# A change to a kernel

A Trainium2 kernel in Tile. Each change is traced through the code before it is run; then its result is given, and at the end why.

## The inputs

From the reference program:

~~~python
D_MODEL = 2048
BATCH = 1
SEQ = 256
DEPTH = 2
N_MIXERS = 3
ROPE_THETA = 500000.0
ROPE_FRACTION = 4
Q_BLOCK = 128
NORM_EPS = 1e-6
ADA_CHUNKS = 6
FFN_HIDDEN = -(-8 * D_MODEL // (3 * 256)) * 256
DA_HEADS = D_MODEL // 128
DA_QK_DIM = 64
DA_V_DIM = 2 * DA_QK_DIM
DA_Q_COLS = DA_HEADS * 2 * DA_QK_DIM
DA_IN = 2 * DA_Q_COLS + DA_HEADS * DA_V_DIM
SSD_INNER = 2 * D_MODEL
SSD_HEAD_DIM = 64
SSD_HEADS = SSD_INNER // SSD_HEAD_DIM
SSD_GROUPS = 8
SSD_HPG = SSD_HEADS // SSD_GROUPS
SSD_STATE = 128
SSD_CONV = 4
SSD_CHUNK = 128
SSD_CONV_DIM = SSD_INNER + 2 * SSD_GROUPS * SSD_STATE
SSD_IN = SSD_INNER + SSD_CONV_DIM + SSD_HEADS
SA_HEADS = D_MODEL // 128
SA_KV_HEADS = 4
SA_HEAD_DIM = 128
SA_REP = SA_HEADS // SA_KV_HEADS
IDX_HEADS = 16
IDX_DIM = 64
TOPK_MAX = 256
SA_IN = SA_HEADS * SA_HEAD_DIM + 2 * SA_KV_HEADS * SA_HEAD_DIM + IDX_HEADS * IDX_DIM + IDX_DIM + IDX_HEADS
kernel_name = 'hybrid_diffattn_ssd_dsa_block'
~~~

The reference program's inputs, by name, type and shape:

~~~text
x: float32 [1, 256, 2048]
c: float32 [1, 2048]
positions: int32 [1, 256]
norm1_g: float32 [2, 2048]
norm2_g: float32 [2, 2048]
ada_w: float32 [2, 2048, 12288]
ada_b: float32 [2, 12288]
ffn_w_gate_up: float32 [2, 2048, 11264]
ffn_w_down: float32 [2, 5632, 2048]
da_w_in: float32 [1, 2048, 6144]
da_w_out: float32 [1, 2048, 2048]
da_q_norm_g: float32 [1, 64]
da_k_norm_g: float32 [1, 64]
da_lambda_q1: float32 [1, 64]
da_lambda_k1: float32 [1, 64]
da_lambda_q2: float32 [1, 64]
da_lambda_k2: float32 [1, 64]
da_subln_g: float32 [1, 128]
ssd_w_in: float32 [1, 2048, 10304]
ssd_conv_w: float32 [1, 4, 6144]
ssd_conv_b: float32 [1, 6144]
ssd_dt_bias: float32 [1, 64]
ssd_a_log: float32 [1, 64]
ssd_d_skip: float32 [1, 64]
ssd_norm_g: float32 [1, 4096]
ssd_w_out: float32 [1, 4096, 2048]
sa_w_in: float32 [0, 2048, 4176]
sa_w_out: float32 [0, 2048, 2048]
sa_q_norm_g: float32 [0, 128]
sa_k_norm_g: float32 [0, 128]
sa_idx_k_norm_g: float32 [0, 64]
~~~

## The kernel

This version passes the check below. Parts that the changes do not touch are left out, as marked.

~~~python
import math
from collections import deque
from contextlib import ExitStack
import concourse.bass as bass
import concourse.tile as tile
from concourse import mybir
from concourse.bass_isa import ReduceOp
from concourse.masks import make_identity
from concourse._compat import with_exitstack
F32 = mybir.dt.float32
F32R = mybir.dt.float32r
BF16 = mybir.dt.bfloat16
# ... lines 13 to 16 left out
PSUM = bass.MemoryType.PSUM
D = 2048
T = 256
F = 5632
EPS = 1e-6
NEG = -1.0e30
INV_FREQ = [1.0, 0.1939227432012558, 0.03760603070259094, 0.007292664609849453,
            0.0014142135623842478, 0.00027424818836152554, 5.3182957344688475e-05,
            1.0313385246263351e-05]
LAMBDA_INIT = 0.8 - 0.6 * math.exp(-0.3 * 0)
# ... lines 27 to 33 stand in the diff
    "da_w_in": [(c, 512) for c in range(0, 6144, 512)],
    "da_w_out": [(c, 512) for c in range(0, 2048, 512)],
    "ffn_w_gate_up": [(c, 512) for c in range(0, 11264, 512)],
    "ffn_w_down": [(c, 512) for c in range(0, 2048, 512)],
    "ssd_w_in": [(c, 512) for c in range(0, 8704, 512)] + [(8704, 384), (9088, 384), (9472, 384), (9856, 448)],
    "ssd_w_out": [(c, 512) for c in range(0, 2048, 512)],
}
GRANULES = [(0, 256), (256, 256), (512, 512), (1024, 512), (1536, 512)]
LAG = 2
class Laid:
    def __init__(self, ap, name, rows, layer=0):
        self.ap, self.pieces = ap, PIECES[name]
        self.at, n = {}, 0
        for col, w in self.pieces:
            self.at[col] = n, w
# ... lines 49 to 51 left out
    def unit(self, row, col, n):
        at, w = self.at[col]
        assert w == n and row % 256 == 0
        return bass.AP(tensor=self.ap.tensor, offset=self.ap.offset + self.base + row * self.width + 256 * at,
                       ap=[[2 * n, 128], [1, 2 * n]])
def lay(w, name):
    import numpy as np
    parts = []
    for m in w:
        blocks = [m[:, c:c + n].reshape(-1, 2, 128, n).transpose(0, 2, 1, 3).reshape(m.shape[0] // 256, -1)
                  for c, n in PIECES[name]]
        parts.append(np.concatenate(blocks, axis=1).reshape(-1))
    return np.ascontiguousarray(np.concatenate(parts)[None, :])
# ... lines 65 to 73 stand in the diff
    c1 = math.floor(r * 512.0) / 512.0
    r -= c1
    c2 = math.floor(r * 2.0 ** 21) / 2.0 ** 21
    r -= c2
    c3 = math.floor(r * 2.0 ** 33) / 2.0 ** 33
    return c1, c2, c3, r - c3
@with_exitstack
def block_kernel(ctx: ExitStack, tc: tile.TileContext, x, c, positions, norm1_g, norm2_g, ada_w, ada_b,
                 ada_m,
# ... lines 83 to 85 left out
    ffn_gu, ffn_dn, da_in, da_out, ssd_in, ssd_out = (
        [Laid(ap, name, rows, layer) for layer in range(2)]
        for ap, name, rows in ((ffn_gu, "ffn_w_gate_up", D), (ffn_dn, "ffn_w_down", F), (da_in, "da_w_in", D),
                               (da_out, "da_w_out", D), (ssd_in, "ssd_w_in", D), (ssd_out, "ssd_w_out", 2 * D)))
    pe, act, dve, pool, sp = nc.tensor, nc.scalar, nc.vector, nc.gpsimd, nc.sync
# ... lines 91 to 107 left out
    const = ctx.enter_context(tc.tile_pool(name="const", bufs=1))
    rawp = ctx.enter_context(tc.tile_pool(name="rawp", bufs=RAW_BUFS))
    wp = ctx.enter_context(tc.tile_pool(name="wp", bufs=W_BUFS))
    actp = ctx.enter_context(tc.tile_pool(name="actp", bufs=4))
    rowp = ctx.enter_context(tc.tile_pool(name="rowp", bufs=1))
    t2 = ctx.enter_context(tc.tile_pool(name="t2", bufs=4))
    sm = ctx.enter_context(tc.tile_pool(name="sm", bufs=16))
    psum = ctx.enter_context(tc.tile_pool(name="psum", bufs=4, space=PSUM))
    ctx.enter_context(tc.manual_schedule())
    def bank(tag):
        return psum.tile([128, 512], F32, tag=tag, name=tag, bufs={"mm": 4, "wk": 3, "po": 1}[tag])
    def tmp(name="tmp"):
# ... lines 120 to 125 stand in the diff
    lagging = []
    waiting = {"u": 0}
    limit = {"u": W_BUFS}
    jobs = deque()
    ripe = deque()
    ada = {"rate": 0.0, "acc": 0.0}
    free = {"wk": 3, "po": 1, "epi": EPI, "e0": 3, "e1": 1, "on": 1}
# ... lines 133 to 136 left out
    def give(what, n=1):
        free[what] += n
    active = []
    pending = deque()
    def start(gen):
        if next(gen, StopIteration) is not StopIteration:
            active.append(gen)
        return gen
    gap = {"n": 0}
    hurry = []
    def step_all():
        for g in list(active):
            if next(g, StopIteration) is StopIteration:
                active.remove(g)
        gap["n"] -= 1
        if pending and gap["n"] <= 0 and pending[0][0]():
            _, g, n = pending.popleft()
            gap["n"] = n
            if next(g, StopIteration) is not StopIteration:
                active.append(g)
    def room():
        if not ada.get("metered"):
            return True
        if max(load["dve"] + 1200.0 * len(ripe), load["dma"]) > load["pe"] + ada["metered"]:
# ... lines 161 to 163 left out
    def tick():
# ... lines 165 to 172 left out
        ada["acc"] = min(ada["acc"] + ada["rate"], 4.0)
        for k in ("dve", "dma"):
            load[k] = max(load[k], load["pe"] - 4000.0)
        while ada["acc"] >= 1.0 and jobs and room():
            jobs.popleft()()
            ada["acc"] -= 1.0
        if not jobs:
            ada["acc"] = 0.0
        step_all()
# ... lines 182 to 188 left out
    def flush_steps():
        while active or pending:
            step_all()
    def step_until(gen):
        while gen in active:
            step_all()
# ... lines 195 to 209 left out
    def call(fn):
        fifo.append(("c", fn))
    def split_unit(w, row, col, n, p=wp):
        raw = rawp.tile([128, 2, 512], F32, tag="raw", name="raw")
        load["dma"] += 1270.0
        sp.dma_start(raw.rearrange("p a n -> p (a n)")[:, :2 * n], w.unit(row, col, n))
        raw = raw.rearrange("p a n -> p (a n)")[:, :2 * n].rearrange("p (a n) -> p a n", n=n)
        wh = p.tile([128, 2, 512], F32R, tag="wh", name="wh", bufs=W_BUFS)
        wl = p.tile([128, 2, 512], F32R, tag="wl", name="wl", bufs=W_BUFS)
        act.copy(wh[:, :, :n], raw)
        low_parts()
        lagging.append(lambda: dve.tensor_tensor(wl[:, :, :n], raw, wh[:, :, :n].bitcast(F32),
# ... lines 222 to 226 left out
    def push_unit(w, row, col, n, mm):
# ... lines 228 to 231 left out
        fifo.append(("u", lambda: mm(u)))
    def load_raw(ap):
        raw = rawp.tile([128, 2, 512], F32, tag="raw", name="raw").rearrange("p a n -> p (a n)")
        sp.dma_start(raw, ap)
        return raw
    def push_raw(ap, fn):
        while len(stream) > 3:
            stream.popleft()[1]()
        raw = load_raw(ap)
        stream.append([LAG, lambda: fn(raw)])
    def products(ps, hl, half, w, n, first, last):
        h, l = hl
        wh, wl = w
        for a in range(2):
            k = 2 * half + a
            pe.matmul(ps[:, :n], h[:, k, :], wh[:, a, :n], start=first and a == 0, stop=False)
            pe.matmul(ps[:, :n], h[:, k, :], wl[:, a, :n], start=False, stop=False)
            pe.matmul(ps[:, :n], l[:, k, :], wh[:, a, :n], start=False, stop=last and a == 1)
    def feature_products(bk, hl, half, w, n, first, last):
        h, l = hl
        wh, wl = w
        for a in range(2):
            k = 2 * half + a
            for v, m in ((wh, h), (wh, l), (wl, h)):
                for f in range(n // 128):
                    o = (f % 2) * 256
                    pe.matmul(bk()[f // 2][:, o:o + 256], v[:, a, f * 128:(f + 1) * 128],
                              m[:, k, :], start=first and a == 0 and v is wh and m is h and f % 2 == 0,
                              stop=last and a == 1 and v is wl, skip_group_check=True)
    class Banks:
        def __init__(self, tags=("mm", "mm")):
            self.tags = tags
            self.b = None
        def __call__(self):
            if self.b is None:
                self.b = [bank(t) for t in self.tags]
            return self.b
    tail = []
    def push_features(bk, hq, w, row, col, n, first, last):
        def run(u, half):
            feature_products(bk, hq(), half, u, n, first and half == 0, last and half == 1)
        for half in range(2):
            push_unit(w, row + half * 256, col, n, lambda u, half=half: run(u, half))
    def push_k4(bk, hq, w, row, col, n, first, last, keep=False, between=None):
        def run(u, half):
            def block(b):
                products(bk()[b], hq()[b], half, u, n, first and half == 0, last and half == 1)
            if keep:
                tail.append(block)
                return 0
            for b in range(2):
                block(b)
                if hurry and b == 0:
                    step_all()
# ... lines 286 to 297 left out
    def split_act(parts):
        h, l = act_tiles()
        for at, src in parts:
            act.copy(at(h), src)
            dve.tensor_tensor(at(l), src, at(h).bitcast(F32), op=ALU.subtract)
        return blocks((h, l))
    ident = const.tile([128, 128], F32, name="ident")
    make_identity(nc, ident)
    class Columns:
        def __init__(self, groups, st, queue):
            self.groups = groups
            self.st = st
            for i, (_, aps) in enumerate(groups):
                r = 0
                for a in aps:
                    queue.dma_start(self.st[r:r + a.shape[0], i, :], a)
                    r += a.shape[0]
        def finish(self, i):
            t = self.groups[i][0]
            n = t.shape[1]
            ps = bank("wk")
            pe.transpose(ps[:, :n], self.st[:n, i, :], ident[:n, :n])
            dve.tensor_copy(t, ps[:, :n])
    gcols = const.tile([128, 65], F32, name="gcols")
    bias_cols = [const.tile([128, 64], F32, name=f"bias{l}") for l in range(2)]
    bias_rows = ada_b.rearrange("l (v k p) -> l v k p", v=6, p=128)
    crows = rowp.tile([16, 128], F32, tag="acc", name="crows", bufs=2)
    sp.dma_start(crows, c.rearrange("o (k p) -> (o k) p", p=128))
    cols0 = Columns([
                     (gcols, [norm1_g.rearrange("l (k p) -> (l k) p", p=128),
                              norm2_g.rearrange("l (k p) -> (l k) p", p=128), subln_g]),
                     (bias_cols[0], [bias_rows[0, v:v + 2].rearrange("v k p -> (v k) p") for v in (0, 3)]),
                     (bias_cols[1], [bias_rows[1, v:v + 2].rearrange("v k p -> (v k) p") for v in (0, 3)])],
                    actp.tile([128, 8, 128], F32, tag="ah", name="stage"), act)
    xt = [const.tile([128, D], F32, name=f"x_{b}") for b in range(2)]
    xq = [[xt[b][:, q * 512:(q + 1) * 512] for q in range(4)] for b in range(2)]
    ones = const.tile([128, 1], F32, name="ones")
    pool.memset(ones, 1.0)
    neghalf = const.tile([128, 16], F32, name="neghalf")
    pool.memset(neghalf, -0.5)
    c32 = const.tile([128, 1], F32, name="c32")
    pool.memset(c32, 1.0 / 32.0)
    n1c = [gcols[:, 0:16], gcols[:, 16:32]]
    n2c = [gcols[:, 32:48], gcols[:, 48:64]]
    b_cols = {(l, v): bias_cols[l][:, 16 * i:16 * i + 16] for l in range(2) for i, v in enumerate((0, 1, 3, 4))}
    subc = const.tile([128, 1], F32, name="subc")
    def rstd_of(ss, n, count, name, out=None):
        v = small(n, name) if out is None else out
        pool.tensor_scalar(v, ss, 1.0 / count, EPS, op0=ALU.mult, op1=ALU.add)
        pool.tensor_tensor(v, v, neghalf[:, :n], op=ALU.pow)
        return v
    ssq = [[const.tile([128, 4], F32, name=f"ssq_{l}_{b}") for b in range(2)] for l in range(2)]
# ... lines 350 to 353 left out
    def ada_job(layer, vec, finish, gate=False):
        st = {}
        last = 16 if gate else 15
        def unit(hf, k):
            def run():
                col = vec * D + hf * 1024
                raw = rawp.tile([128, 2, 512], F32, tag="raw", name="raw")
                rv = raw.rearrange("p a n -> p (a n)")
                load["dma"] += 1270.0
                if k == 16:
                    sp.dma_start(rv, bcast(ada_b[layer, col:col + 1024], 1024))
                else:
                    sp.dma_start(rv, ada_w[layer, k * 128:(k + 1) * 128, col:col + 1024])
                def use():
                    if k == 0:
                        st["acc"] = rowp.tile([128, 1024], F32, tag="acc", name="acc", bufs=2)
                        dve.tensor_scalar(st["acc"], rv, cT[:, 0:1], None, op0=ALU.mult)
                    else:
                        acc = st["acc"]
                        dve.scalar_tensor_tensor(acc, rv, 1.0 / 128.0 if k == 16 else cT[:, k:k + 1], acc,
                                                 op0=ALU.mult, op1=ALU.add)
                    if k == last:
                        acc = st["acc"]
                        ripe.append([1, lambda: finish(acc, hf)])
                ripe.append([RIPE, use])
            return run
        for hf in range(2):
            for k in range(last + 1):
                jobs.append(unit(hf, k))
    sums = tc.dram_tile([2, 8, 128], F32, name="sums")
    def to_cols(acc, finish, hf):
        def steps():
            if ada.get("by_pool"):
                row = rowp.tile([128, D], F32, tag="gate", name="row")
                for i in range(2):
                    o = slice(i * 512, i * 512 + 512)
                    pool.partition_all_reduce(row[:, o], acc[:, o], 128, ReduceOp.add)
                pool.dma_start(sums[hf].rearrange("k p -> (k p)")[None, :], row[0:1, 0:1024])
                t = tmp("sums")[:8, :128]
                pool.dma_start(t, sums[hf])
                for _ in range(10):
                    yield
                yield from take("wk")
                ps = bank("wk")
                pe.transpose(ps[:, :8], t, ident[:8, :8])
                yield
                finish(ps[:, :8])
                give("wk")
                return
            yield from take("wk")
            ps = bank("wk")
            for k in range(8):
                pe.matmul(ps[:, k:k + 1], acc[:, k * 128:(k + 1) * 128], ones, start=True, stop=True)
            yield
            finish(ps[:, :8])
            give("wk")
        active.append(steps())
    def fin_shift(key, bias):
        t = mods["T", key] = const.tile([128, 16], F32, name=f"sh{key}")
        def f(acc, hf):
            sl = slice(8 * hf, 8 * hf + 8)
            to_cols(acc, lambda ps: dve.tensor_tensor(t[:, sl], ps, bias[:, sl], op=ALU.add), hf)
        return f
    def fin_scale(key, bias, g):
        t = mods["S", key] = const.tile([128, 16], F32, name=f"sc{key}")
        def f(acc, hf):
            sl = slice(8 * hf, 8 * hf + 8)
            def finish(ps):
                dve.tensor_tensor(t[:, sl], ps, bias[:, sl], op=ALU.add)
                dve.scalar_tensor_tensor(t[:, sl], t[:, sl], 1.0, g[:, sl], op0=ALU.add, op1=ALU.mult)
            to_cols(acc, finish, hf)
        return f
    def fin_gate(key):
        def f(acc, hf):
            if hf == 0:
                mods["G", key] = rowp.tile([128, D], F32, tag="gate", name="gate")
# ... lines 430 to 434 left out
    class Norm:
# ... lines 436 to 439 left out
        def rstd(self, b):
            s = small(1, "ssum")
            dve.tensor_reduce(s, ssq[self.par][b], axis=AX.X, op=ALU.add)
            self.r[b] = rstd_of(s, 1, D, "rstd")
# ... lines 444 to 450 left out
        def transposes(self, b, q, xn, tag="wk"):
            ps = bank(tag)
# ... lines 453 to 455 left out
        def finish(self, b, q, on_act=False, later=False):
            ps = self.ps.pop((b, q))
            hm = tmp("hm")
            if q not in self.whole:
                self.whole[q] = act_tiles()
                self.h[q] = blocks(self.whole[q])
            h, l = self.h[q][b]
            hm3 = hm.rearrange("p (k t) -> p k t", k=4)
            for a in range(2):
                for i in (2 * a, 2 * a + 1):
                    k = 4 * q + i
                    o, p = hm3[:, i, :], ps[:, i * 128:(i + 1) * 128]
                    if on_act:
                        act.activation(o, p, AF.Identity, bias=self.Tm[:, k:k + 1], scale=self.S[:, k:k + 1])
                    else:
                        dve.tensor_scalar(o, p, self.S[:, k:k + 1], self.Tm[:, k:k + 1],
                                          op0=ALU.mult, op1=ALU.add)
            for a in range(2):
                k2 = slice(2 * a, 2 * a + 2)
                act.copy(h[:, k2, :], hm3[:, k2, :])
            def low():
                for a in range(2):
                    k2 = slice(2 * a, 2 * a + 2)
                    dve.tensor_tensor(l[:, k2, :], hm3[:, k2, :], h[:, k2, :].bitcast(F32), op=ALU.subtract)
            if later:
                return low
            low()
# ... lines 483 to 487 left out
        def push(self, w, col, n, bk, features=False, after=None):
            for q in range(4):
                self.push_q(q, w, col, n, bk, features)
                if after and q == 1:
                    call(after)
    def ahead_unit(end, i):
        w, col, n = end["next"]
        end.setdefault("xs", []).append(split_unit(w, i * 256, col, n, end["xp"]))
    def cross(end, norm, w, col, n, bk, leave):
        resid, xs = end["resid"], end["xs"]
        def first(b, q, halves=(0, 1)):
# ... lines 499 to 513 left out
        norm.finish(0, 0)
        low = norm.finish(0, 1, True, True)
# ... lines 516 to 524 left out
        first(0, 0)
        first(0, 1, (0,))
# ... lines 527 to 529 left out
        first(0, 1, (1,))
        norm.finish(1, 0)
        low = norm.finish(1, 1, True, True)
        low2 = norm.finish(0, 2, False, True)
# ... lines 534 to 538 left out
        first(1, 0)
        first(1, 1, (0,))
        norm.transposes(1, 2, xn2)
        first(1, 1, (1,))
        leave()
        norm.finish(1, 2, True)
# ... lines 545 to 547 left out
        norm.finish(0, 3)
        low_parts()
        norm.finish(1, 3, True)
    def residual(ps, b, ch, gate, par, final=False):
        t = tmp("res")
        dve.tensor_tensor(t, ps, gate[:, ch * 512:(ch + 1) * 512], op=ALU.mult)
        dve.tensor_tensor(xq[b][ch], xq[b][ch], t, op=ALU.add)
        if final:
            q = sp if ch == 3 else pool
# ... lines 557 to 559 left out
    def residuals(bk, ch, key, par, final=False, blocks=(0, 1)):
# ... lines 561 to 563 left out
    dc = ph.enter_context(tc.tile_pool(name="dc", bufs=1))
    op_ = ph.enter_context(tc.tile_pool(name="op", bufs=8))
    pha = ExitStack()
    dp = pha.enter_context(tc.tile_pool(name="dp", bufs=1))
    for b in range(2):
        sp.dma_start(xt[b], x[0, b * 128:(b + 1) * 128, :])
    wide = rowp.tile([128, D], F32, tag="gate", name="junk")
    rx = []
    def row_scale(b):
        s = small(1, "ssum")
        act.activation(wide, xt[b], AF.Square, accum_out=s)
        rx.append(rstd_of(s, 1, D, "rstd"))
    row_scale(0)
    ps = bank("wk")
    pe.transpose(ps[:, :16], crows, ident[:16, :16])
    cT = const.tile([128, 16], F32, name="cT")
    act.activation(cT, ps[:, :16], AF.Silu)
    cT32 = dp.tile([128, 512], F32, tag="on", name="cT32", bufs=1).rearrange("p (k m) -> p k m", m=32)
    dve.tensor_copy(cT32, cT[:, :, None].to_broadcast([128, 16, 32]))
    row_scale(1)
    c32m = dp.tile([128, 128], F32, name="c32m")
    pool.memset(c32m, 1.0 / 32.0)
    gate0 = mods["G", "m0"] = rowp.tile([128, D], F32, tag="gate", name="gate")
    posi = dc.tile([128, 2], I32, name="posi")
    pool.dma_start(posi, positions.rearrange("o (b t) -> t (o b)", t=128))
    gbs, gcol = {}, {}
    for nm, g in (("q", q_g), ("k", k_g)):
        gbs[nm] = dc.tile([128, 16], F32, name=f"gb{nm}")
        pool.dma_start(gbs[nm], bcast(g[0], 16))
        gcol[nm] = dc.tile([128, 1], F32, name=f"gc{nm}")
        for cc in range(2):
            pool.dma_start(gcol[nm][64 * cc:64 * cc + 64, :], g[0].rearrange("(d o) -> d o", o=1))
    lv = dc.tile([128, 4, 64], F32, name="lv")
    for i, v in enumerate((lq1, lk1, lq2, lk2)):
        pool.dma_start(lv[:, i, :], bcast(v[0], 64))
    ls = dc.tile([128, 2], F32, name="ls")
    def rotary_tables():
        posf = dc.tile([128, 2], F32, name="posf")
        dve.tensor_copy(posf, posi)
        ang = dc.tile([128, 2, 8], F32, name="ang")
        for i in range(8):
            dve.tensor_scalar(ang[:, :, i], posf, INV_FREQ[i], None, op0=ALU.mult)
        lm = tmp("lm")[:, :128].rearrange("p (i d) -> p i d", i=2)
        dve.tensor_tensor(lm, lv[:, 0:4:2, :], lv[:, 1:4:2, :], op=ALU.mult)
        dve.tensor_reduce(ls, lm, axis=AX.X, op=ALU.add)
        yield
        parts = two_pi_parts()
        trig = []
        for name, off in (("sin", 0.0), ("cos", 0.25)):
            t = dc.tile([128, 2, 8], F32, name=name)
            kk = dc.tile([128, 2, 8], F32, name=name + "k")
            kh = dc.tile([128, 2, 8], F32, name=name + "h")
# ... lines 616 to 623 left out
            for p in parts[:3]:
# ... lines 625 to 628 left out
            dve.scalar_tensor_tensor(t, kk, -parts[3], t, op0=ALU.mult, op1=ALU.add)
# ... lines 630 to 632 left out
            trig.append(t)
# ... lines 634 to 640 left out
        dve.tensor_scalar(nlam, nlam, -LAMBDA_INIT, None, op0=ALU.add)
        for nm, sc in (("q", 0.125), ("k", 1.0)):
            gb, gc = gbs[nm], gcol[nm]
            A = dc.tile([128, 2, 16], F32, name=f"A{nm}")
            Bt = dc.tile([128, 2, 16], F32, name=f"B{nm}")
            g1 = gb[:, None, 0:8].to_broadcast([128, 2, 8])
            g2 = gb[:, None, 8:16].to_broadcast([128, 2, 8])
            dve.tensor_tensor(A[:, :, 0:8], cos, g1, op=ALU.mult)
            dve.tensor_tensor(A[:, :, 8:16], cos, g2, op=ALU.mult)
# ... lines 650 to 652 left out
            tabs[nm] = (A, Bt)
# ... lines 654 to 659 left out
    nlam = dc.tile([128, 1], F32, name="nlam")
    negm = []
    for qb in range(2):
        m = dc.tile([128, 512], BF16, name=f"negm{qb}")
# ... lines 664 to 668 left out
        negm.append(m)
    identb = dc.tile([128, 128], BF16, name="identb")
    dve.tensor_copy(identb, ident)
    S0 = const.tile([128, 16], F32, name="S0")
    T0 = const.tile([128, 16], F32, name="T0")
    xT = [dp.tile([128, 4, 256], F32, tag=t, name=f"x{t}", bufs=2) for t in ("qT", "qT", "kT", "kT")]
    whole, hq = {}, {}
    def turn_x(q):
        for b in range(2):
            xn = tmp("xn")
            dve.tensor_scalar(xn, xq[b][q], rx[b], None, op0=ALU.mult)
            ps = bank("wk")
            for i in range(4):
                pe.transpose(ps[:, i * 128:(i + 1) * 128], xn[:, i * 128:(i + 1) * 128], ident)
            act.copy(xT[q][:, :, b * 128:(b + 1) * 128], ps.rearrange("p (k t) -> p k t", k=4))
    def modulate(gi):
        f, n = GRANULES[gi]
        for k in range(f // 128, (f + n) // 128, 2):
# ... lines 687 to 691 left out
            k2 = slice(2 * half, 2 * half + 2)
# ... lines 693 to 696 left out
            act.copy(h[:, k2, :], hm)
# ... lines 698 to 700 left out
    def item(vec, f, u):
        at = ((vec * 8 + f // 256) * 4 + u) * 131072
        return bass.AP(tensor=ada_m.tensor, offset=ada_m.offset + at, ap=[[1024, 128], [1, 1024]])
    def sums_of(vec, f, n, tag):
        st, items = {}, []
        def use(raw, sub, u):
            if sub == 0 and u == 0:
                st["ps"] = bank(tag)
            o = sub * 256
            for a in range(4):
                k = 4 * u + a
                pe.matmul(st["ps"][32 * a:32 * a + 32, o:o + 256], cT32[:, k, :], raw[:, a * 256:(a + 1) * 256],
                          start=(u == 0), stop=(u == 3), tile_position=(0, 32 * a), skip_group_check=True)
            if u == 3 and o + 256 == n:
                st["sb"] = tmp("adasb")
                act.copy(st["sb"][:, :n], st["ps"][:, :n])
        for sub in range(n // 256):
            for u in range(4):
                items.append((item(vec, f + 256 * sub, u), lambda raw, sub=sub, u=u: use(raw, sub, u)))
        return st, items
    def granule(gi):
        f, n = GRANULES[gi]
        sl = slice(f // 128, (f + n) // 128)
        nk = n // 128
        out_ = []
        for vec in range(2):
            st, items = sums_of(vec, f, n, ("po", "wk")[vec])
            def finish(vec=vec, st=st):
                ps2 = bank("wk")
                for i in range(nk):
                    pe.matmul(ps2[:, i:i + 1], st["sb"][:, i * 128:(i + 1) * 128], c32, start=True, stop=True)
                t = S0 if vec else T0
                dve.tensor_tensor(t[:, sl], ps2[:, :nk], b_cols[0, vec][:, sl], op=ALU.add)
                if vec:
                    dve.scalar_tensor_tensor(t[:, sl], t[:, sl], 1.0, n1c[0][:, sl], op0=ALU.add, op1=ALU.mult)
# ... lines 736 to 752 stand in the diff
    part = {}
    ready = {}
    def epilogue(nm, dst, n, src):
        A, Bt = tabs[nm]
        yield from take("epi")
        sqs = []
        for b in range(2):
            sq = tmp("sq")
            act.activation(sq, src[b], AF.Square)
            sqs.append(sq)
# ... lines 763 to 765 left out
        for b in range(2):
            ss = small(8, "qss")
            dve.tensor_reduce(ss, sqs[b].rearrange("p (g d) -> p g d", d=64), axis=AX.X, op=ALU.add)
            rs.append(rstd_of(ss, 8, 64, "qr", rq[hg][b] if nm == "q" else None))
# ... lines 770 to 777 left out
        for b in range(2):
            rt = dp.tile([128, 8, 16], F32, tag="rt", name="rt", bufs=2)
# ... lines 780 to 783 left out
            rts.append(rt)
        yield
        for b in range(2):
            dve.tensor_tensor(q3[b][:, :, 0:16], q3[b][:, :, 0:16],
                              A[:, b, None, :].to_broadcast([128, 8, 16]), op=ALU.mult)
            dve.tensor_tensor(q3[b][:, :, 0:16], q3[b][:, :, 0:16], rts[b], op=ALU.add)
        yield
        for b in range(2):
            yield from take("wk")
            ps = bank("wk")
# ... lines 794 to 801 left out
    def complete(n):
# ... lines 803 to 806 left out
        def steps():
            while hg >= 2 and begun[hg - 2] < 3:
                yield
            nm = "qk"[i]
            dst = dp.tile([128, 4, 256], F32, tag=f"{nm}T", name=f"{nm}T", bufs=2)
            yield from epilogue(nm, dst, n, part[n])
        start(steps())
# ... lines 814 to 816 left out
    index = {k: n for n, k in enumerate(keys)}
    def attend(hg, qb, heads):
# ... lines 819 to 822 left out
        sc = [bank("wk"), bank("wk")]
        s3 = [t.rearrange("p (h k) -> p h k", k=nk) for t in sc]
        for cc in range(2):
            pe.matmul(sc[cc], identb, negm[qb], start=True, stop=False, skip_group_check=True)
        for i, h in enumerate(heads):
            for cc in range(2):
                r = slice(64 * cc, 64 * cc + 64)
                pe.matmul(s3[cc][:, i, :], qT[r, h, qb * 128:(qb + 1) * 128], kT[r, h, :nk], start=False,
                          stop=(i == nh - 1), skip_group_check=True)
# ... lines 832 to 840 left out
        for cc in range(2):
# ... lines 842 to 848 left out
            e.append(ex)
# ... lines 850 to 863 left out
        ps = bank("wk")
# ... lines 865 to 870 left out
        act.copy(a, p3)
# ... lines 872 to 876 left out
        if heads[0] == 0:
            yield from take("po")
            pos[hg, qb] = bank("po")
# ... lines 880 to 882 left out
        for i, h in enumerate(heads):
# ... lines 884 to 890 left out
        yield from take("on")
# ... lines 892 to 894 left out
        for h in range(4):
            hs = slice(h * 128, (h + 1) * 128)
# ... lines 897 to 904 left out
        on = dp.tile([128, 512], F32, tag="on", name="on", bufs=1)
        for h in range(4):
            hs = slice(h * 128, (h + 1) * 128)
            act.mul(on[:, hs], po[:, hs], r[:, h:h + 1])
# ... lines 909 to 911 left out
        ps = bank("wk")
        for h in range(4):
            pe.transpose(ps[:, h * 128:(h + 1) * 128], on[:, h * 128:(h + 1) * 128], ident)
        give("on")
# ... lines 916 to 919 left out
        act.activation(oh, ps3, AF.Copy, scale=subc)
        dve.scalar_tensor_tensor(ol, ps3, subc, oh.bitcast(F32), op0=ALU.mult, op1=ALU.subtract)
        give("wk")
        oT[hg].append((oh, ol))
    for hg in range(4):
        for qb, heads in ((0, (0, 1, 2, 3)), (1, (0, 1)), (1, (2, 3))):
            pending.append((lambda hg=hg: index[hg, 0] in ready and index[hg, 1] in ready,
                            attend(hg, qb, heads), PACE))
    rq = [[dc.tile([128, 8], F32, name=f"rq{hg}_{b}") for b in range(2)] for hg in range(4)]
    hold = {}
    def put_aside(n, bk):
        hg, i = keys[n]
        fresh = n not in part
        if fresh:
            tag = ("oh", "ol", "v")[i]
            part[n] = [(dp if i == 2 else op_).tile([128, 4, 128], F32, tag=tag, name=f"part{tag}",
                                                    bufs=8).rearrange("p a n -> p (a n)") for b in range(2)]
        for b in range(2):
            if fresh:
                act.copy(part[n][b], bk[b])
            else:
                dve.tensor_tensor(part[n][b], part[n][b], bk[b], op=ALU.add)
    def push_step(n, half, first, last):
        hg, i = keys[n]
        if first:
            hold[n] = Banks()
        bk, q = hold[n], half // 2
        def run(u):
# ... lines 948 to 953 stand in the diff
    A, B = 8, 12
    order = [(n, 0) for n in range(A)] + [(n, 0) for n in range(A, B)]
    order += [(n, 1) for n in range(B - 1, A - 1, -1)] + [(n, 1) for n in range(A)]
    order += [(n, h) for n in range(A - 1, -1, -1) for h in (2, 3)]
# ... lines 958 to 964 stand in the diff
            if m == n:
                return len(others) < 2
            others.add(m)
        return False
# ... lines 969 to 992 stand in the diff
                (ap, use), finish = todo.popleft()
# ... lines 994 to 1012 stand in the diff
        if last:
# ... lines 1014 to 1021 stand in the diff
    aside = [xq[0][2], xq[0][3]]
    def until_output(g):
        while len(oT[g]) < 2:
            step_all()
    def keep_sum():
        for b in range(2):
            act.copy(aside[b], bks[0]()[b])
    def read_x(b, qs):
# ... lines 1030 to 1035 stand in the diff
            ps = (bks[ch] if ch else rest)()[b]
            if ch == 0:
                dve.tensor_tensor(aside[b], aside[b], ps, op=ALU.add)
                ps = aside[b]
            residual(ps, b, ch, mods["G", "m0"], 1)
        if ch == 0:
            read_x(0, (2, 3))
    def attention_over():
        flush_steps()
        hurry.clear()
        read_x(1, range(4))
        pha.close()
        phx = end["phx"] = ExitStack()
        end["xp"] = phx.enter_context(tc.tile_pool(name="xp0", bufs=1))
    for ch, g in [(ch, g) for ch in range(3) for g in range(3)]:
        if ch == 0:
            call(lambda g=g: until_output(g))
# ... lines 1053 to 1058 stand in the diff
        push_k4(bks[ch] if ch else rest, lambda g=g: oT[g], wo, g * 512, ch * 512, 512, ch == 0 or ch == 3 and g == 0,
                g == 3, ch == 3 and g >= 2, between=lambda ahead=ahead: [ahead_unit(end, i) for i in ahead])
        if (ch, g) in ((0, 3), (2, 3), (3, 0)):
            call(lambda i={0: 1, 2: 0, 3: 2}[ch]: add_sums(i))
    def leave_da():
        end["phx"].close()
        ph.close()
    def dump(end):
# ... lines 1067 to 1072 left out
        for b in range(2):
            sp.dma_start(out[0, b * 128:(b + 1) * 128, :], xt[b])
    end.update(resid=lambda b: residuals(bks[3], 3, "m0", 1, blocks=(b,)), leave=leave_da)
# ... lines 1076 to 1078 left out
    def ffn(layer, end, first_jobs, final):
        key = f"f{layer}"
        st = {}
# ... lines 1082 to 1084 left out
        def enter():
# ... lines 1086 to 1088 left out
            st["low"] = low.enter_context(tc.tile_pool(name=f"low{layer}", bufs=1))
            st["top"] = top.enter_context(tc.tile_pool(name=f"top{layer}", bufs=1))
            first_jobs()
            ada.update(rate=len(jobs) / 164, metered=0, by_pool=True)
        aT = []
        def gate_done(bk, sg):
            for b in range(2):
                t = tmp("sg")
                act.activation(t, bk()[b], AF.Silu)
                sg.append(t)
        def up_done(j, bk, sg):
            for b in range(2):
                dve.tensor_tensor(sg[b], sg[b], bk()[b], op=ALU.mult)
            def rest():
                yield
                t = st["top" if j < 6 else "low"].tile([128, 4, 256], F32, name=f"aT_{j}")
                for b in range(2):
                    ps = bank("wk")
                    for i in range(4):
                        pe.transpose(ps[:, i * 128:(i + 1) * 128], sg[b][:, i * 128:(i + 1) * 128], ident)
                    act.copy(t[:, :, b * 128:(b + 1) * 128], ps.rearrange("p (k t) -> p k t", k=4))
                aT.append(t)
            active.append(rest())
# ... lines 1112 to 1115 left out
        for j in range(11):
# ... lines 1117 to 1122 left out
            call(lambda bk=bk, sg=sg: gate_done(bk, sg))
            bk = Banks()
            norm.push(wgu, F + j * 512, 512, bk, after=(lambda: split(0)) if j == 10 else None)
            call(lambda j=j, bk=bk, sg=sg: up_done(j, bk, sg))
            if layer == 0 and j in (2, 4):
                call(ssd_load if j == 2 else ssd_finish)
        nxt = {"next": (ssd_in[0], 9856, 448)}
        def down():
            flush_jobs()
            ada_job(layer, 5, fin_gate(key), gate=True)
            ada["rate"] = 34 / 72
        def free_top():
            top.close()
            if not final:
                phx = ExitStack()
                nxt["xp"] = phx.enter_context(tc.tile_pool(name=f"xp{layer + 1}", bufs=1))
                nxt["leave"] = lambda: (phx.close(), low.close())
        call(down)
        bks = [Banks(t) for t in (("mm", "mm"), ("mm", "mm"), ("wk", "wk"), ("wk", "po"))]
        order = [(j, ch) for j in range(9) for ch in range(4)]
        order += [(j, ch) for j in (9, 10) for ch in range(3)] + [(9, 3), (10, 3)]
        for j, ch in order:
            if (j, ch) == (0, 2):
                call(flush_steps)
# ... lines 1147 to 1149 left out
            if ch == 0 and j < 10:
                call(lambda j=j: split(j + 1))
            if (j, ch) == (6, 0):
                call(free_top)
            if j == 10 and ch < 3:
                if ch == 0:
                    call(flush_jobs)
                call(lambda ch=ch: residuals(bks[ch], ch, key, 0, final))
# ... lines 1158 to 1167 left out
    def ssd_consts():
        const2 = ctx.enter_context(tc.tile_pool(name="const2", bufs=1))
        for nm, n in (("cw0", 96), ("cw1", 96), ("cb", 80), ("dsk", 64), ("aneg", 64), ("dtb", 64)):
            H[nm] = const2.tile([128, n], F32, name=nm)
    def ssd_load():
        cwv = conv_w[0].rearrange("w (k p) -> (w k) p", p=128)
        H["cols"] = Columns([(H["cw0"], [cwv[0:96]]), (H["cw1"], [cwv[96:192]]),
                             (H["cb"], [conv_b[0].rearrange("(k p) -> k p", p=128),
                                        ssd_ng[0].rearrange("(k p) -> k p", p=128)])],
                            rawp.tile([128, 8, 128], F32, tag="raw", name="stage"), pool)
        for nm, v in (("dsk", d_skip), ("aneg", a_log), ("dtb", dt_bias)):
            act.dma_start(H[nm], bcast(v[0], 64))
    def ssd_finish():
        for i in range(3):
            H["cols"].finish(i)
# ... lines 1183 to 1193 left out
    ph, phd, phb, phq = [ExitStack() for _ in range(4)]
# ... lines 1195 to 1197 left out
    def enter():
        end["leave"]()
        S["y0"] = ph.enter_context(tc.tile_pool(name="y0", bufs=1))
        sd = phd.enter_context(tc.tile_pool(name="sd", bufs=1, side="right"))
# ... lines 1202 to 1206 left out
        S["gp"] = phd.enter_context(tc.tile_pool(name="gp", bufs=1, side="right"))
        bp = S["bp"] = phb.enter_context(tc.tile_pool(name="bp", bufs=1, side="right"))
# ... lines 1209 to 1215 left out
        ada_job(1, 2, fin_gate("m1"), gate=True)
        ada.update(rate=0.0)
# ... lines 1218 to 1232 left out
    def conv_tokens(banks, n, dst, cts):
        for b in range(2):
            act.copy(dst[:, :, b * 128:(b + 1) * 128], banks[b][:, :n * 128].rearrange("p (k c) -> p k c", k=n))
        yield
        def transposes(p):
            ps = bank("wk")
# ... lines 1239 to 1244 left out
        ps = transposes(0)
# ... lines 1246 to 1256 left out
    def step_sizes(ps):
# ... lines 1258 to 1283 left out
        ps = bank("wk")
# ... lines 1285 to 1295 left out
        ps = bank("wk")
# ... lines 1297 to 1299 left out
        at = bp.tile([64, 256], F32, name="at")
        dve.tensor_copy(at, ps[0:64, 0:256])
        give("wk")
        yield
        sp.dma_start(acd, at)
    def state_products():
        bc, cb, tri = S["bc"], S["cb"], S["tri"]
        for g in range(8):
            yield from take("wk")
            ps = bank("wk")
# ... lines 1310 to 1314 left out
            act.copy(cb[:, g, 128:256], ps[:, 128:256])
# ... lines 1316 to 1319 left out
        S["y1"] = ph.enter_context(tc.tile_pool(name="y1", bufs=1))
        S["gq"] = phq.enter_context(tc.tile_pool(name="gq", bufs=1, side="right"))
# ... lines 1322 to 1327 left out
    def x_steps(g, banks):
# ... lines 1329 to 1331 left out
        for b in range(2):
            yield from take("wk")
            ps = bank("wk")
# ... lines 1335 to 1345 left out
    def load_decay(g):
        abc = S["abc", g] = S["gq"].tile([128, 8, 256], F32, tag="abc", name="abc")
        sp.dma_start(abc, bass.AP(tensor=acd.tensor, offset=acd.offset + 8 * g * 256,
                                  ap=[[0, 128], [256, 8], [1, 256]]))
    def y_steps(g, banks):
# ... lines 1351 to 1368 left out
        def intra(b):
            py = bank("wk")
# ... lines 1371 to 1381 left out
        while xg[g] in active:
# ... lines 1383 to 1396 left out
        pi = bank("po")
# ... lines 1398 to 1402 left out
        ss = [small(1, "yss") for _ in range(2)]
# ... lines 1404 to 1417 left out
        r.append(rstd_of(ss[1], 1, 512, "yr"))
        yT = S["yT", g] = S["y0" if g < 4 else "y1"].tile([128, 2, 4, 128], F32, name=f"yT{g}")
        for b in range(2):
            yield from take("wk")
            ps = bank("wk")
# ... lines 1423 to 1435 left out
    for col, n in ((9856, 448), (8192, 512), (8704, 384), (9088, 384), (9472, 384)):
# ... lines 1437 to 1441 left out
        def take_bc(bk=bk, n=n, col=col):
# ... lines 1443 to 1445 left out
            if n == 448:
                gens.append(step_sizes(bk()))
# ... lines 1448 to 1455 left out
        call(take_bc)
# ... lines 1457 to 1461 left out
    call(lambda: ada.update(rate=len(jobs) / ADA_UNITS))
    for g in range(8):
# ... lines 1464 to 1469 left out
        call(take_x)
# ... lines 1471 to 1474 left out
        call(take_z)
    wo = ssd_out[0]
    nxt = {"next": (ffn_gu[1], 0, 512)}
    def free_work():
# ... lines 1479 to 1481 left out
        nxt["xp"] = phx.enter_context(tc.tile_pool(name="xp_s", bufs=1))
        nxt["leave"] = lambda: (phx.close(), ph.close())
    order = [(g, ch) for g in range(8) for ch in (0, 1)] + [(g, ch) for g in range(6) for ch in (2, 3)]
    order += [(6, 2), (7, 2), (6, 3), (7, 3)]
    bks = [Banks(t) for t in (("mm", "mm"), ("mm", "mm"), ("wk", "wk"), ("wk", "po"))]
    seen = []
    for g, ch in order:
# ... lines 1489 to 1494 left out
    for g, ch in order:
# ... lines 1496 to 1518 left out
def kernel(**inputs):
# ... lines 1520 to 1524 left out
    for name in _INS:
        if name == "ada_m":
            a = lay_mods(inputs["ada_w"][0])
        elif name in PIECES:
# ... lines 1529 to 1532 left out
        args.append(nc.dram_tensor(f"in_{name}", a.shape, mybir.dt.from_np(a.dtype), kind="ExternalInput").ap())
# ... lines 1534 to 1538 left out
~~~

## The check

Each version is built for the chip and then run in the instruction-level simulator with its race detector on. The run must end, and the outputs must be finite and agree with the reference within bounds. A version can fail by a data race, a semaphore race, a deadlock, NaN or inf, wrong values, a read of memory that it has not written, or a refusal by the build. The simulator fills memory that was never written with NaN and refuses most reads of bytes that still belong to an earlier tile. Tile gives a tile its slot at its first write; tiles of one tag take their slots in the order in which the code first writes them, while other ready work may be reordered; a deadlock over slots is found when the kernel is built.

## Change 1, to the kernel above

~~~diff
--- before.py
+++ after.py
@@ -27,7 +27,7 @@
 RAW_BUFS = 7
 W_BUFS = 4
 RIPE = 1
-PACE = 4
+PACE = 5
 EPI = 3
 ADA_UNITS = 140
 PIECES = {
@@ -65,9 +65,9 @@
 def lay_mods(w):
     import numpy as np
     parts = []
-    for v in range(3):
-        for f in range(v * D, v * D + D, 256):
-            parts.append(w[:, f:f + 256].reshape(4, 4, 128, 256).transpose(0, 2, 1, 3).reshape(-1))
+    for v, kt, n in ((0, 4, 256), (1, 4, 256), (2, 8, 128)):
+        for f in range(v * D, v * D + D, n):
+            parts.append(w[:, f:f + n].reshape(16 // kt, kt, 128, n).transpose(0, 2, 1, 3).reshape(-1))
     return np.ascontiguousarray(np.concatenate(parts)[None, :])
 def two_pi_parts():
     r = 2.0 * math.pi
@@ -120,6 +120,8 @@
         return t2.tile([128, 512], F32, tag="t2", name=name)
     def small(n, name="sm"):
         return sm.tile([128, 8], F32, tag="sm", name=name)[:, :n]
+    def small128(name):
+        return t2.tile([128, 512], F32, tag="t2", name=name)[:, :128]
     def bcast(ap1, n):
         return bass.AP(tensor=ap1.tensor, offset=ap1.offset, ap=[[0, 128], [1, n]])
     fifo = deque()
@@ -736,17 +738,35 @@
                     modulate(gi)
             out_ += [(it, None) for it in items[:-1]] + [(items[-1], finish)]
         return out_
-    def gate_items():
-        out_ = []
-        for ch in range(4):
-            st, items = sums_of(2, ch * 512, 512, "wk")
-            def finish(ch=ch, st=st):
-                ps2 = bank("wk")
-                pe.matmul(ps2, c32m, st["sb"], start=True, stop=True)
-                o = slice(ch * 512, ch * 512 + 512)
-                dve.tensor_tensor(gate0[:, o], gate0[:, o], ps2, op=ALU.add)
-            out_ += [(it, None) for it in items[:-1]] + [(items[-1], finish)]
-        return out_
+    gate = {"next": 0, "raws": []}
+    def gate_load():
+        c = gate["next"]
+        if c < 16 and not gate["raws"]:
+            gate["next"] += 1
+            for u in range(2):
+                at = (64 + 2 * c + u) * 131072
+                gate["raws"].append(load_raw(bass.AP(tensor=ada_m.tensor, offset=ada_m.offset + at,
+                                                     ap=[[1024, 128], [1, 1024]])))
+    def gate_sum():
+        if not gate["raws"]:
+            return
+        raws, gate["raws"] = gate["raws"], []
+        c = gate["next"] - 1
+        ps = bank("mm")
+        for u, raw in enumerate(raws):
+            for a in range(8):
+                k, g = 8 * u + a, a % 4
+                pe.matmul(ps[32 * g:32 * g + 32, 0:128], cT32[:, k, :], raw[:, a * 128:(a + 1) * 128],
+                          start=(k < 4), stop=(k >= 12), tile_position=(0, 32 * g), skip_group_check=True)
+        sb = small128("gsum")
+        act.copy(sb, ps[:, 0:128])
+        def steps():
+            yield
+            pe.matmul(ps[:, 128:256], c32m, sb, start=True, stop=True, skip_group_check=True)
+            yield
+            o = slice(c * 128, c * 128 + 128)
+            dve.tensor_tensor(gate0[:, o], gate0[:, o], ps[:, 128:256], op=ALU.add)
+        active.append(steps())
     oT = [[] for _ in range(4)]
     wi = da_in[0]
     keys = [(0, 0), (0, 1), (0, 2), (1, 0), (1, 1), (1, 2), (2, 0), (2, 1), (2, 2), (3, 0), (3, 1), (3, 2)]
@@ -948,6 +968,8 @@
             assert half in made_halves
             for b in range(2):
                 products(bk()[b], hq[q][b], half % 2, u, 512, first, last)
+                if hurry and b == 0:
+                    step_all()
         push_unit(wi, half * 256, i * D + hg * 512, 512, run)
         if last:
             call(lambda: put_aside(n, bk()))
@@ -958,7 +980,7 @@
     order += [(n, h) for n in range(A) for h in (4, 5)]
     order += [(n, h) for n in (A - 1, A - 2) for h in (6, 7)]
     order += [(n, h) for n in range(A - 2) for h in (6, 7)]
-    order += [(n, h) for n in range(A, B) for h in (2, 3, 4, 5, 6, 7)]
+    order += [(n, h) for n in (A + 1, A + 2, A, A + 3) for h in (2, 3, 4, 5, 6, 7)]
     def stays(at):
         n, others = order[at][0], set()
         for m, _ in order[at + 1:]:
@@ -969,24 +991,25 @@
     first = granule(0)
     raws = [load_raw(it[0]) for it, _ in first[:6]]
     for q in range(4):
-        turn_x(q)
+        if q < 3:
+            turn_x(q)
+        if q == 2:
+            for k in range(3):
+                cols0.finish(k)
+            dve.tensor_scalar(subc, gcols[:, 64:65], 1.0 - LAMBDA_INIT, None, op0=ALU.mult)
         for i in (2 * q, 2 * q + 1):
             first[i][0][1](raws[i])
         if q == 0:
             raws += [load_raw(it[0]) for it, _ in first[6:]]
-        if q == 2:
-            for k in range(3):
-                cols0.finish(k)
-            dve.tensor_scalar(subc, gcols[:, 64:65], 1.0 - LAMBDA_INIT, None, op0=ALU.mult)
-    sp.dma_start(gate0, bcast(ada_b[0, 2 * D:3 * D], D))
+    for _, finish in first:
+        if finish:
+            finish()
+    turn_x(3)
     ada_job(0, 3, fin_shift("f0", b_cols[0, 3]))
     ada_job(0, 4, fin_scale("f0", b_cols[0, 4], n2c[0]))
-    gates = gate_items()
     todo = deque()
-    for gi, n in ((1, 10), (2, 2), (3, 8), (4, 12)):
+    for gi in range(1, 5):
         todo.extend(granule(gi))
-        todo.extend(gates[:n])
-        del gates[:n]
     def ada_items(n):
         for _ in range(n):
             if todo:
@@ -994,19 +1017,17 @@
                 push_raw(ap, use)
                 if finish:
                     stream.append([LAG + 1, finish])
-    for _, finish in first:
-        if finish:
-            call(finish)
     open_ = set()
-    pace = 0.0
     for at, (n, half) in enumerate(order):
-        pace += 1.5
-        ada_items(int(pace))
-        pace -= int(pace)
+        if at % 2 == 1:
+            ada_items(2)
         if at == 2:
             call(lambda: active.append(rotary_tables()))
-        if at == 56:
-            call(lambda: ada.update(rate=1.1))
+            sp.dma_start(gate0, bcast(ada_b[0, 2 * D:3 * D], D))
+        if at == 4:
+            call(lambda: ada.update(rate=0.55))
+        if at == 60:
+            call(lambda: hurry.append(1))
         last = not stays(at)
         push_step(n, half, n not in open_, last)
         open_.add(n)
@@ -1014,8 +1035,12 @@
             open_.discard(n)
             if not any(m == n for m, _ in order[at + 1:]):
                 call(lambda n=n: complete(n))
+                call(gate_sum)
+            elif at >= 43:
+                call(gate_sum)
+        if at >= 42:
+            call(gate_load)
     wo = da_out[0]
-    call(lambda: hurry.append(1))
     bks = {ch: Banks() for ch in range(4)}
     rest = Banks(("wk", "wk"))
     end = {"next": (ffn_gu[0], 0, 512)}
@@ -1030,6 +1055,7 @@
         for q in qs:
             pool.dma_start(xq[b][q], x[0, b * 128:(b + 1) * 128, q * 512:(q + 1) * 512])
     def add_sums(ch):
+        assert gate["next"] == 16 and not gate["raws"], gate["next"]
         if ch == 2:
             flush_jobs()
         for b in range(2):
@@ -1053,6 +1079,8 @@
         push_k4(bks[ch], lambda g=g: oT[g], wo, g * 512, ch * 512, 512, g == 0, g == 2 and ch == 0)
         if (ch, g) == (0, 2):
             call(keep_sum)
+        if ch < 2 and g in (0, 2):
+            call((gate_load, gate_sum)[g // 2])
     call(attention_over)
     for ch, g in ((1, 3), (0, 3), (2, 3), (3, 0), (3, 1), (3, 2), (3, 3)):
         ahead = {(3, 0): (0,), (3, 1): (1,), (3, 2): (2,), (3, 3): (3,)}.get((ch, g), ())
~~~

### Trace

1. The diff, hunk by hunk.
- `PACE` 4 to 5: step spacing of attention starts.
- `lay_mods`: vector 2 is laid in 128-column chunks of two items with 8 k-tiles each (DRAM `ada_m`).
- `small128`: one more user of tag `t2` (4 slots).
- `gate_items` becomes `gate_load`/`gate_sum`: two `raw` slots (of 7), one `mm` bank (of 4), and reads of `cT32`, `c32m` and `gate0`.
- `push_step`: an extra `step_all()` under `hurry`.
- `order`: the tail becomes 9, 10, 8, 11.
- Prologue: `turn_x(3)`, the column finishes and the first granule's finishes move; the `gate0` bias DMA moves to `at == 2`.
- `ada_items(2)` on odd `at`; ada rate 0.55 from `at == 4`; `hurry` set at 60.
- Gate calls after `last` steps from 43, loads from 42, an assert in `add_sums`, and two spare calls in the output loop.

2. DRAM layout. For vectors 0 and 1, `reshape(4, 4, 128, 256)` is the old form: 2·8·4 = 64 items of 131072 elements. For vector 2, `reshape(2, 8, 128, 128).transpose(0, 2, 1, 3)` gives two items per chunk, each with 128 rows of 1024. `at = (64 + 2 * c + u) * 131072` reaches item 64 at c=0,u=0 and 95 at c=15,u=1. Row p holds k = 8u+a at columns a·128, which is what `raw[:, a * 128:(a + 1) * 128]` with `k = 8 * u + a` reads. This closes.

3. Gate arithmetic. Quadrant g takes k = g, g+4, g+8, g+12. `start=(k < 4)` fires once per quadrant, and the Trainium skill's PSUM page says `first_mm` clears the bank's bits only over the written quadrants, so the four groups stay independent. The second matmul, into columns 128:256, clears bits for the whole bank, but columns 0:128 are complete and only read. `c32m` is 1/32, and 32 equal rows in each of four quadrants give the right sum. Operands are legal: PE writes PSUM, ACT and DVE read it. This closes.

4. Does the gate finish all 16 chunks? Positions: 40 to 55 are n=0..7 with halves 4,5; 56 to 59 are n=7 and n=6; 60 to 71 are n=0..5; 72 to 95 are 9, 10, 8, 11. From 43, `last` is true at 43, 45, 47, 49, 51. At 53 (n=6) only n=7 intervenes, so it stays; 55 stays. Then 57, 59, then 61, 63, 65, 67, 69, 71: thirteen sums. Then 77, 83 and 89 make sixteen; 95 finds no raws. Every gap contains a `gate_load`. The assert `gate["next"] == 16` holds, and the last three sums run at positions 77, 83 and 89.

5. Bank tag `mm`. The tight place is 51 to 54: the gate bank from 51, two banks for n=6 from 52, two more for n=7 at 54, five against four. `steps()` emits its matmul on its second step and its add on its third; three units stand between the sum and unit 54. With one step per unit the gate matmul precedes unit 54 on PE. The add on DVE depends by data on that matmul and on the earlier bias DMA into `gate0`, so no cycle is visible. The `tick` call sites are left out, so this closes only as far as the printed lines go.

6. Granule supply. Granules 1 to 4 need 8+16+16+16 = 56 items; two on each odd `at` end them at 7, 23, 39 and 55. The halves are first needed at 12, 24, 40 and 56. The last pair is only one unit ahead of need, but `run` is deferred through `fifo`, while `LAG + 1` is 3. The lines that apply the queue depth are left out; no failure follows. Prologue: `b_cols` are written by `cols0.finish` at q=2, before the finishes; granule 0 needs only k=0,1 of `xT[0]`. This closes.

7. `gate0`. Its tag `gate` was last used by `wide`, whose readers end with `row_scale(1)`. The bias DMA at `at == 2` is its first write and precedes the first gate add. This closes.

8. Lifetime of `cT32`. Its allocation is `cT32 = dp.tile([128, 512], F32, tag="on", name="cT32", bufs=1)`. The attention tail has `on = dp.tile([128, 512], F32, tag="on", name="on", bufs=1)`. Same pool, same tag, one slot. The first `on` can therefore take its slot only when every reader of `cT32` has finished. Before the change the readers were 8 for granule 0 and 88 items in `todo`, at 1.5 per step: the last was pushed near `at` = 58, before n=0 even completed at 61. After the change the readers include `cT32[:, k, :]` in `gate_sum`, through position 89.

9. Does a first `on` come before position 89 in the code? `complete` for n=0 and n=1 is called at 61 and 63, and n=2 (its v) at 65. From `at == 60`, `hurry` adds a second `step_all()` per unit, so two steps per unit if `tick` gives one. From 63 to 89 stand 26 units, about 52 steps. The epilogue shows a handful of yields and `attend(0, 0, (0, 1, 2, 3))` a comparable number; with hidden ones, 25 to 30 steps put the first `on` near 76 to 79. The last chunk still waits at 89. `attend` for hg 0, qb 0 has all heads in one generator, so it reaches the `on` lines itself.

10. Is something keeping `on` back? `yield from take("on")` guards it, but `free` starts with `"on": 1`, and the printed gate code neither takes nor gives `on`. The credit therefore admits the first `on` while `cT32` holds the physical slot. The lines 884 to 894 are left out, yet the diff does not touch them.

11. The cycle. `act.mul(on[:, hs], po[:, hs], r[:, h:h + 1])` waits for the release of `cT32`. The release waits for the PE matmuls of the `gate_sum` at 83 or 89. On PE, `pe.transpose(ps[:, h * 128:(h + 1) * 128], on[:, ...], ident)` comes earlier in the code and needs `on`; PE matmuls run in program order by the TensorE page, and the pool runs under `manual_schedule`. On ACT, `act.copy(wh[:, :, :n], raw)` for the following units stands behind the blocked `act.mul`, and that queue is strict FIFO by the same page. So the gate matmuls can never be reached: a deadlock over slots, found at the build.

12. Remaining places. `c32m` has its own tag in `dp`, and `pha.close()` follows `flush_steps()`: safe. Raw slots: two gate, two unit, two stream, one ada make seven of seven, tight but a prior unit's raw frees through DVE alone. The order 9, 10, 8, 11 delays hg 2's v to 89; whether `attend` waits for it is left out.

13. Weighing. The one fault that follows from printed lines is the single `on` slot, held by `cT32` past the first attention output. Only the exact position of the first `on` is estimated, and the margin is about ten units. The forecast is a deadlock over the `on` slot, ahead of the unseen v question.

Verdict before the run: it deadlocks (chance of passing: 9 in 100).

### Result

The version deadlocked.

~~~text
DeadlockException: Deadlock detected!
Tile on_3063 (needed by I-3064, InstActivation from kernel.py::928) is waiting for a slot of tag 'on' (without tag= or offset=, a tile's tag is its name) of pool 'dp' (bufs=1); all of that tag's slots are held by cT32_136.
Tile raw_3216 (needed by I-3217, InstDMACopy from kernel.py::217) is waiting for a slot of tag 'raw' (without tag= or offset=, a tile's tag is its name) of pool 'rawp' (bufs=7); all of that tag's slots are held by raw_3011, raw_3051, raw_3053, raw_3095, raw_3143, raw_3174, raw_3203.
If the tiles on a line above must be live at the same time, raise bufs= for their tag or give some of them another tag.
  line 1563, in kernel: with tile.TileContext(nc) as tc:
~~~

## Trying a fix

Steps 8 to 11 found this fault. `on_3063` waits for the single `on` slot of `dp`, still held by `cT32_136` for the later `gate_sum` calls. `raw_3216`, with all seven slots held, likely waits behind the same blocked ACT queue.

~~~diff
--- before.py
+++ after.py
@@ -753,9 +753,11 @@
         raws, gate["raws"] = gate["raws"], []
         c = gate["next"] - 1
+        crep = tmp("crep").rearrange("p (k m) -> p k m", m=32)
+        dve.tensor_copy(crep, cT[:, :, None].to_broadcast([128, 16, 32]))
         ps = bank("mm")
         for u, raw in enumerate(raws):
             for a in range(8):
                 k, g = 8 * u + a, a % 4
-                pe.matmul(ps[32 * g:32 * g + 32, 0:128], cT32[:, k, :], raw[:, a * 128:(a + 1) * 128],
+                pe.matmul(ps[32 * g:32 * g + 32, 0:128], crep[:, k, :], raw[:, a * 128:(a + 1) * 128],
                           start=(k < 4), stop=(k >= 12), tile_position=(0, 32 * g), skip_group_check=True)
         sb = small128("gsum")
~~~

Each gate sum now reads a fresh copy of the persistent `cT`, so the last readers of `cT32` are the granule items, pushed by position 55. No space is added. `crep` and `gsum` can share one `t2` slot in turn, because the readers of `crep` precede the write of `gsum`. The remaining risks are a full `t2` tag, the `mm` count near position 54, and the moved value columns of head group 2, all resting partly on left-out lines. Chance of passing: 69 in 100.

The patched version passed the check.

The run confirms that every slot wait now resolves and that the outputs agree; the patched version was not run on a chip. The patch cures the fault and keeps all sixteen gate sums where the change put them. It gives up some independence: each sum with raws loaded first waits for a DVE copy and a `t2` slot. Granule items still read `cT32` in the `on` slot. The `raw_3216` reading and the named risks rested partly on left-out lines.

## Why change 1 failed

The slot rule decides: where a tag has one slot, the next tile waits at its first write until the last use of the tile that holds the slot is done. In the passing kernel `cT32` was read by the 8 items of granule 0 and by 88 items in `todo`; at 1.5 per position the last was pushed near `at` 58, before key 0 completes at 61. The build stopped while ordering instructions, so no program exists.

The trace in hindsight. The forecast was right, for the right cause. Steps 8, 9 and 11 decided it. False steps: 1, "two spare calls in the output loop": `ch < 2 and g in (0, 2)` queues four. 5, "three units stand between the sum and unit 54": two, units 52 and 53. 7, "whose readers end with `row_scale(1)`": the printed lines only write `wide`, though its last use is indeed there. 10, "The lines 884 to 894 are left out": line 891 is printed, and it is the `yield from take("on")` that the step quotes. 12, a raw "frees through DVE alone": `act.copy(wh[:, :, :n], raw)` on ACT reads it too, as step 11 itself implies.

The result settles the estimate in step 9 that `on` comes before the last gate sum; its 76 to 79 was a guess resting on left-out yields. Steps 5, 6 and 10 also leaned on left-out lines. The patched version keeps the late completion of key 8 at 89 and the `mm` count of step 5, and it passed, so neither stops the build.

To carry over. When a change spreads the reads of a tile over later steps, list the other tiles that share its tag and count the tag's slots. Then check that the last read does not wait, through data or through an engine's queue, for the first write of the tile that needs its slot.
